# A change to a kernel

A Trainium2 kernel in raw Bass. Each change is traced through the code before it is run; then its result is given, and at the end why.

## The inputs

From the reference program:

~~~python
D_MODEL = 1024
BATCH = 1
SEQ = 512
DEPTH = 2
MEM_LEN = 256
Q_BLOCK = 128
MAX_GROUPS = 8
N_BRANCHES = 4
BRANCH_WIDTH = 256
MLA_HEADS = 4
MLA_NOPE = 64
MLA_ROPE = 32
MLA_V = 64
MLA_Q_RANK = 384
MLA_KV_RANK = 256
ROPE_THETA = 10000.0
SB_HEADS = 4
SB_HEAD_DIM = 64
FOX_HEADS = 4
FOX_HEAD_DIM = 64
MEM_HEADS = 4
MEM_HEAD_DIM = 64
MERGE_RANK = 128
RMS_EPS = 1e-6
LN_EPS = 1e-5
DEEPNORM_ALPHA = (2 * DEPTH) ** 0.25
DEEPNORM_BETA = (8 * DEPTH) ** -0.25
IN_SPLITS = (
    MLA_Q_RANK,
    MLA_KV_RANK,
    MLA_ROPE,
    3 * SB_HEADS * SB_HEAD_DIM,
    3 * FOX_HEADS * FOX_HEAD_DIM,
    FOX_HEADS,
    MEM_HEADS * MEM_HEAD_DIM,
    N_BRANCHES * BRANCH_WIDTH,
    MERGE_RANK,
)
IN_WIDTH = sum(IN_SPLITS)
HEAD_DIM = 64
GRID_W = 64
NQ_A = 4
NKV_A = 2
NQ_B = 4
NKV_B = 2
NH_C = 4
NQ_D = 4
NKV_D = 2
DIFF_DIM = HEAD_DIM // 2
BRANCH_W = 4 * HEAD_DIM
D_MIX = 4 * BRANCH_W
WINDOW = 128
NA_KH = 8
NA_KW = 16
EPS = 1e-6
NEG_INF = -1e30
_drawn_inputs = setup_inputs
def setup_inputs(seed=0):
    out = dict(first_inputs(seed))
    for name, value in second_inputs(seed + 1).items():
        if name != "x":
            out[name + "_2"] = value
    return out
def setup_inputs(seed=0):
    import zlib
    import numpy as np
    out = dict(_drawn_inputs(seed))
    spreads = {}
    factors = {'mem': 5.462,
     'mla_q_norm': 8.0,
     'mla_w_qb': 4.766,
     'mla_kv_norm': 8.0,
     'mla_w_kvb': 3.329,
     'fox_forget_bias': 3.524,
     'w_mem_kv': 5.187,
     'norm_g_2': 4.154,
     'qn_a_2': 8.0,
     'kn_a_2': 8.0,
     'sink_b_2': 8.0,
     'rpb_c_2': 8.0,
     'lam_q2_2': 4.734,
     'lam_k2_2': 8.0,
     'subln_d_2': 8.0,
     'final_g_2': 2.779}
    for name, (base, spread) in spreads.items():
        noise = np.random.default_rng([zlib.crc32(name.encode()), seed]).standard_normal(out[name].shape)
        drawn = base * np.exp(spread * noise) if base else spread * noise
        out[name] = __import__('jax').numpy.asarray(drawn.astype(out[name].dtype))
    for name, factor in factors.items():
        out[name] = (out[name] * factor).astype(out[name].dtype)
    return out
~~~

## The kernel

This version passes the check below. Parts that the changes do not touch are left out, as marked.

~~~python
import itertools
from contextlib import ExitStack
import numpy as np
import concourse.bass as bass
import concourse.mybir as mybir
F32 = mybir.dt.float32
F32R = mybir.dt.float32r
I32 = mybir.dt.int32
ALU = mybir.AluOpType
ACT = mybir.ActivationFunctionType
AXX = mybir.AxisListType.X
P = 128
S = 512
D = 1024
# ... lines 15 to 18 left out
CONST_COLS = {}
# ... lines 20 to 23 left out
def constants():
    parts = []
    at = 0
    def put(name, a):
        nonlocal at
        a = np.asarray(a, np.float32)
        if a.shape[0] < P:
            a = np.concatenate([a, np.zeros((P - a.shape[0], a.shape[1]), np.float32)])
        CONST_COLS[name] = (at, at + a.shape[1])
        at += a.shape[1]
        parts.append(a)
    p = np.arange(P)[:, None]
# ... lines 36 to 44 stand in the diff
    put("zero", np.zeros((P, 1)))
    ma, mb = np.zeros((P, 5)), np.zeros((P, 5))
# ... lines 47 to 68 left out
    qc, kc = p % 64, np.arange(64)[None, :]
# ... lines 70 to 88 left out
CONSTS = constants()
TABLES = rope_tables()
class Signal:
    def __init__(self, sem, step=1):
        self.sem, self.step, self.n, self.values = sem, step, 0, {}
    def mark(self, *keys, ends=()):
        self.n += self.step
        for k in keys:
            self.values[k] = self.n
        for use in ends:
            use.ended[self] = self.n
        return self.step
    def at(self, key):
        return self.values.get(key, 0)
class Counted:
    def then_inc(self, sem, n):
        return self
    def wait_ge(self, sem, n):
        return self
# ... lines 108 to 116 left out
    def wait_ge(self, signal, value):
        if self.seen.get(signal, 0) < value:
            self.seen[signal] = value
            self.e.wait_ge(signal.sem, value)
class Use:
    def __init__(self, slot, before):
        self.slot, self.before, self.ended = slot, before, {}
    def free(self):
        return self.before.ended.items() if self.before else ()
# ... lines 126 to 128 left out
    def take(self):
        assert not self.busy
        self.busy, self.latest = True, Use(self, self.latest)
        return self.latest
# ... lines 133 to 135 left out
    def take(self):
        return min((s for s in self.slots if not s.busy), key=lambda s: s.since).take()
GIVEN = itertools.count(1)
def give(*uses):
    for u in uses:
        u.slot.busy, u.slot.since = False, next(GIVEN)
# ... lines 142 to 151 left out
    if br in ("mla", "sb", "fox"):
# ... lines 153 to 164 left out
    return out
# ... lines 166 to 172 stand in the diff
        return 128 * (hi - lo) * (3.36 if s["br"] in ("mla", "fox") else 1.68)
    if k == "turn":
        lo, hi = keys_of(s["br"], s["i"])
        return 109 * (hi - lo)
# ... lines 177 to 183 left out
def weights_in_order():
    out = []
    for l in range(2):
        for name, c0, n in (("mq", 2212, 256), ("g3", 3236, 256)):
# ... lines 188 to 195 stand in the diff
        out += [("mga", 9, 128, l, 128 * m) for m in range(8)]
# ... lines 197 to 199 left out
        for br, o in (("A", 0), ("B", 768), ("C", 1536), ("D", 2560)):
# ... lines 201 to 206 left out
WEIGHTS = weights_in_order()
LOGS, TANHS, GATES = "natural_log_exp_and_others", "exp_and_others", "sigmoid_and_others"
FUNCTIONS = {"gate": (GATES,), "sqk": (GATES,), "qk": (LOGS, TANHS), "dqk": (LOGS, TANHS), "mtanh": (TANHS,)}
FUNCTIONS.update((k, (LOGS,)) for k in ("rroot", "qnormed", "dsquares", "norm_x", "rms1", "foxgate", "lambdas"))
def plan(known):
    steps, measured, table = [], {}, [None]
    def put(kind, **at):
        sets = FUNCTIONS.get(kind)
        if sets and table[0] not in sets:
            table[0] = sets[0]
            steps.append(Step("set", name=sets[0]))
        if kind == "table" and at["n"] == 12:
            table[0] = LOGS
        steps.append(Step(kind, **at))
        return steps[-1]
    banks = [Slot(i) for i in range(8)]
    ALL, G, OB = Ring(banks), Ring(banks[0:3]), Ring(banks[7:8])
    GR, AT = [ALL], Ring(banks[3:7])
    TM, TA = Ring([Slot(i) for i in range(3)]), Ring([Slot(i) for i in range(3, 6)])
# ... lines 226 to 239 left out
    def tick():
        for g in aside:
            next(g, None)
        if due:
            j, c = due.pop(0)
            put("cast", j=j, c=c)
            if not due:
                wload()
    def wnext(name):
        i = st["i"]
        assert WEIGHTS[i][0] == name, (WEIGHTS[i], name)
        if i == 0:
            wsplit()
        while due:
            tick()
        wsplit()
        st["i"] += 1
        return i
    def wdone(j):
        last = next(s for s in reversed(steps) if s.kind == "mm" and s["j"] == j)
        last.a["done"] = True
# ... lines 261 to 267 left out
    def gemm(mode, j, c0, c1, act, ks, n=S, tile=0, b=None, off=0, start=True):
        if b is None:
            b = GR[0].take()
        yield from pieces(ks, start=start, mode=mode, j=j, c0=c0, c1=c1, act=act, n=n, tile=tile, b=b, off=off)
        return b
# ... lines 273 to 284 left out
    def features(ep, i, src=()):
        for half in range(2):
# ... lines 287 to 290 left out
    def gate(name, ep, br, l):
        w = wnext(name)
        held = []
        for c in range(2):
            held.append((yield from gemm("fm", w, 128 * c, 128 * c + 128, ("x", ep), range(8))))
            if c == 0:
                yield
        u = U.take()
        put("gate", l=l, br=br, u=u, banks=held)
        give(*held)
        wdone(w)
        yield u
# ... lines 303 to 346 left out
        before, late = None, None
# ... lines 348 to 409 left out
        GR[0], AT.slots = (Ring(banks[0:2]), banks[2:7]) if tag[0] == "D" else (G, banks[3:7])
# ... lines 411 to 444 left out
        GR[0] = ALL
# ... lines 446 to 494 left out
    def mla_proj(l, box):
# ... lines 496 to 526 left out
        sq.append(TM.take())
        put("rawsquare", l=l, n=3, tm=sq[3])
        yield
# ... lines 530 to 603 stand in the diff
    def merge_term(l, m, n, w, k0, c0, first):
        b = yield from gemm("up", w, c0, c0 + 128, ("mr", l), (k0 + 2,))
        tm = TM.take()
# ... lines 607 to 639 left out
    for l in range(2):
# ... lines 641 to 648 left out
        box = {}
        tail = alongside(f"mem{l}", attention(l, "mem", softmax_front, out_gated(u, 6)), mla_proj(l, box))
        u_before, u, box = u, box["u"], {}
# ... lines 652 to 656 left out
        def sb_proj():
            yield from gate_into(box, "g1", "sb", l)
# ... lines 659 to 665 stand in the diff
        tail = alongside(f"sb{l}", attention(l, "sb", stick_front, out_gated(u, 2)), fox_proj(l, box), then(tail, u_before))
        u_before, u = u, box["u"]
# ... lines 668 to 768 left out
        tm = TM.take()
# ... lines 770 to 785 left out
        box, tail = {}, iter(())
# ... lines 787 to 804 left out
        def part(i, m, k, b=None):
            fresh = b is None
            return drain(gemm("tok2", first["w"], 512 * m, 512 * m + 512, ("yd", l, k), (k,), tile=i, b=b, start=fresh))
        for n, br in enumerate("ABCD"):
# ... lines 809 to 830 left out
        GR[0] = ALL
# ... lines 832 to 872 left out
def bcast(src, l, n, p=P):
    row = src[l:l + 1, 0:n]
    return bass.AP(row.tensor, row.offset, [[0, p], [1, n]])
def rows(src):
    return src.rearrange("(k p) c -> p k c", p=P)
# ... lines 878 to 881 left out
def build(nc, ctx, a, out):
    def sb(name, shape, dt=F32):
        return ctx.enter_context(nc.sbuf_tensor(name, shape, dt))
    cst = sb("cst", [P, CONSTS.shape[1]])
    xh, xl = sb("xh", [P, 8, S], F32R), sb("xl", [P, 8, S], F32R)
    yh, yl = sb("yh", [P, 8, S], F32R), sb("yl", [P, 8, S], F32R)
    wr = sb("wr", [P, 2, 2048])
    wh, wl = sb("wh", [P, 2, 2048], F32R), sb("wl", [P, 2, 2048], F32R)
    setA = sb("setA", [P, 5120])
    setB = sb("setB", [P, 4096])
    u = sb("u", [P, 2, 2, S])
    prob = sb("prob", [P, 3, 2048])
    tmp = sb("tmp", [P, 6, S])
    tmpz, nwt = sb("tmpz", [P, S]), sb("nwt", [P, S])
    tbias = sb("tbias", [P, 2, 896])
# ... lines 897 to 903 stand in the diff
    stats = sb("stats", [P, 4, 36])
    banks = [ctx.enter_context(nc.psum_tensor(f"pb{i}", [P, S], F32)) for i in range(8)]
    def C(name, p0=0, p1=P):
        lo, hi = CONST_COLS[name]
        return cst[p0:p1, lo:hi]
# ... lines 909 to 911 left out
    def bank(use):
        return banks[use.slot.i][:, :]
    def tm(use):
        return tmp[:, use.slot.i, :]
# ... lines 916 to 919 left out
    def sm(use, c, n=1):
# ... lines 921 to 924 left out
    xres = prob[:, 1:3, :].rearrange("p a (t c) -> p (a t) c", t=2)
# ... lines 926 to 938 stand in the diff
    grow = setA[:, 4 * D:5 * D]
    def raw(n):
# ... lines 941 to 953 stand in the diff
    SCALE = {"mla": float(96 ** -0.5)}
    names = {}
    def pcol(name, k=0, p0=0, p1=P, n=1):
        c0 = names[name] + k
        return par[p0:p1, c0:c0 + n]
    col = 0
# ... lines 960 to 964 left out
        return nc.dram_tensor(name, (S, D), F32, kind="Internal").ap().rearrange("(t p) c -> p t c", p=P)
# ... lines 966 to 971 left out
    feat, gemm, logit, turned, heado, aux = (signal(n) for n in ("feat", "gemm", "logit", "turned", "heado", "aux"))
# ... lines 973 to 987 stand in the diff
    def n_chunks(j):
# ... lines 989 to 995 stand in the diff
                return [((0, 2), (0, n), src[768 + 128 * s:896 + 128 * s, :].rearrange("(k p) c -> p k c", p=64),
# ... lines 997 to 1012 left out
        if name in ("mga", "mgb"):
            up = a["w_merge_up"][l].rearrange("p (n c) -> p n c", n=4)
            c, ns = slice(c0, c0 + n), MERGE_FIRST if name == "mga" else (2,)
            return ([((3 * k, 3 * k + 2), (0, n), rows(a["w_branch"][l, b][:, c]), (0, P)) for k, b in enumerate(ns)] +
# ... lines 1017 to 1023 stand in the diff
        if s.kind == "mm":
            LAST_READ[s["act"][0:2]] = s["b"]
    def tensor_program(e):
        w = Waits(e)
        def weights_ready(j, upto):
            c = (upto - 1) // 512
            w.wait_ge(w_lo, w_lo.at((j, c - c % 2)))
            if c:
                w.wait_ge(w_lo2, w_lo2.at((j, c - 1 + c % 2)))
        def act_ready(act):
# ... lines 1034 to 1050 left out
            elif what == "yd":
                w.wait_ge(a_lo, a_lo.at(("dsplit", act[1], act[2])))
        def heads_ready(l, br):
            if br == "mem":
                w.wait_ge(v_copy, v_copy.at(("head", l, br, "q", 1)))
                if l == 0:
                    w.wait_ge(a_copy, a_copy.at(("mkv", 0, 0, 1)))
                    w.wait_ge(v_copy, v_copy.at(("mkv", 0, 1, 1)))
# ... lines 1059 to 1065 stand in the diff
                w.wait_ge(v_copy, v_copy.at(("vturn", l, br)))
            else:
                if br == "fox":
                    w.wait_ge(v_fn, v_fn.at(("foxrow", l, 3)))
                w.wait_ge(v_copy, v_copy.at(("value", l, br, 2)))
                w.wait_ge(a_copy, a_copy.at(("value", l, br, 3)))
        for s in STEPS:
# ... lines 1073 to 1096 left out
            elif k == "mm":
                j, b, mode, n, tile = s["j"], s["b"], s["mode"], s["n"], s["tile"]
                c0, c1, act = s["c0"], s["c1"], s["act"]
                if s["first"]:
# ... lines 1101 to 1116 stand in the diff
                    elif mode == "up":
                        ps = bank(b)
                        lh, ll, rh, rl = h_[:, q, c0:c1], l_[:, q, c0:c1], mrh[:, :], mrl[:, :]
                    elif mode == "br":
                        r = 2 * act[2] + q - s["k0"]
# ... lines 1122 to 1130 stand in the diff
                    else:
                        ps = bank(b)[:, s["off"]:s["off"] + c1 - c0]
                        lh, ll, rh, rl = ah[:, q, tl], al[:, q, tl], h_[:, q, c0:c1], l_[:, q, c0:c1]
# ... lines 1134 to 1140 left out
            elif k in ("qk", "sqk"):
                l, br, c, i = s["l"], s["br"], s["c"], s["i"]
                lo, hi = keys_of(br, i)
# ... lines 1144 to 1147 left out
                q_, k_, _ = QKV[br]
                ti, tk = slice(128 * i, 128 * i + 128), slice(128 * lo, 128 * hi)
                for half, b in enumerate(s["b"]):
# ... lines 1151 to 1164 stand in the diff
                for b in s["b"]:
                    for g, v in b.free():
                        w.wait_ge(g, v)
                q_, k_, _ = QKV["D"]
                for r, b in enumerate(s["b"]):
                    rr = slice(32 * r, 32 * r + 32)
                    t = e.matmul(bank(b), q_[rr, c, 128 * i:128 * i + 128], k_[rr, :], start=True, stop=True,
                                 tile_position=(32 * r, 0))
# ... lines 1173 to 1212 left out
            elif k == "squares":
                b = s["b"]
                w.wait_ge(d_tail, d_tail.at("tail"))
# ... lines 1216 to 1218 left out
                w.wait_ge(a_fn, a_fn.at(("square", s["tm"])))
# ... lines 1220 to 1236 stand in the diff
                for g, v in b.free():
                    w.wait_ge(g, v)
                w.wait_ge(v_copy, v_copy.at(("pair", s["src"])))
# ... lines 1240 to 1257 left out
                t.then_inc(feat.sem, feat.mark(b, ends=(s["tm"],)))
    def scalar_program(e):
        w = Waits(e)
        def act(o, i, f, scale=1.0, bias=None, **kw):
            return e.activation(o, i, f, bias=C("zero", 0, i.shape[0]) if bias is None else bias, scale=scale, **kw)
        for s in STEPS:
# ... lines 1264 to 1297 left out
            elif k == "head" and s["part"] == "k":
# ... lines 1299 to 1301 left out
                if br == "fox":
                    w.wait_ge(p_fn, p_fn.at(("zeros", l)))
                    for half in range(2):
                        p0 = 64 * half
                        t = e.copy(QKV[br][1][p0:p0 + 64, 2 * c + half, :], bank(b)[p0:p0 + 64, :])
                        t.then_inc(a_copy.sem, a_copy.mark(ends=(b,)))
# ... lines 1308 to 1314 stand in the diff
                w.wait_ge(gemm, gemm.at(b))
                w.wait_ge(heado, heado.at(("heado", l, BEFORE[br], 1)))
                t = e.copy(QKV[br][2][:, i, :], bank(b)[:, 0:256])
                t.then_inc(a_copy.sem, a_copy.mark(("value", l, br, i), ends=(b,)))
# ... lines 1319 to 1324 left out
                    t.then_inc(a_fn.sem, a_fn.mark(("gate", s["u"], c)))
# ... lines 1326 to 1340 left out
                act(tm(s["tm"]), raw(s["n"]), ACT.Square).then_inc(a_fn.sem, a_fn.mark(("square", s["tm"])))
# ... lines 1342 to 1345 left out
                act(tm(s["tm"]), bank(s["b"]), ACT.Ln, 1.0 / s["dim"], C("eps6")).then_inc(a_fn.sem, a_fn.mark())
                w.wait_ge(a_fn, a_fn.n)
                act(tm(s["tm"]), tm(s["tm"]), ACT.Exp, -0.5).then_inc(a_fn.sem, a_fn.mark(("root", s["tm"])))
            elif k == "normed":
                for n in s["grp"]:
                    w.wait_ge(v_fn, v_fn.at(("normed", s["l"], n)))
                    if s["l"]:
                        w.wait_ge(gemm, gemm.at(LAST_READ["y", 0]))
                    else:
                        w.wait_ge(gemm, gemm.at(LAST_READ["mem",]))
# ... lines 1356 to 1384 stand in the diff
                act(e_, e_, ACT.Ln, bias=C("one", 0, 36)).then_inc(a_fn.sem, a_fn.mark(("foxgate", s["l"])))
            elif k == "mergeup":
# ... lines 1387 to 1389 left out
                e.copy(mrh[:, :], bank(s["b"])).then_inc(a_hi.sem, a_hi.mark(("mergeup", s["l"])))
# ... lines 1391 to 1549 left out
    def vector_program(e):
# ... lines 1551 to 1579 left out
        for s in STEPS:
# ... lines 1581 to 1590 left out
            elif k == "feat":
# ... lines 1592 to 1594 left out
                h_, l_ = (yh, yl) if ep == "mem" else (xh, xl)
                t = e.tensor_tensor(l_[at], bank(b).rearrange("p (k c) -> p k c", k=4), h_[at].bitcast(F32), ALU.subtract)
                t.then_inc(a_lo.sem, a_lo.mark(("feat", ep, i, half), ends=(b,)))
            elif k == "table":
                n = s["n"]
                magic = float(1.5 * 2 ** 23)
                if n == 0:
# ... lines 1602 to 1608 stand in the diff
                    if n % 4 == 0:
                        t = e.tensor_scalar(kk, ang, float(np.float32(1 / period)), magic, ALU.mult, ALU.add)
                        t.then_inc(v_fn.sem, v_fn.mark())
                        w.wait_ge(v_fn, v_fn.n)
                        e.tensor_scalar(kk, kk, magic, None, ALU.subtract).then_inc(v_fn.sem, v_fn.mark())
# ... lines 1614 to 1624 left out
                    t.then_inc(v_fn.sem, v_fn.mark("tables"))
# ... lines 1626 to 1675 left out
                    t.then_inc(v_fn.sem, v_fn.mark(("gate", s["u"]), ends=(b,)))
# ... lines 1677 to 1687 left out
            elif k in ("raw", "rawcopy"):
                w.wait_ge(gemm, gemm.at(s["b"]))
                t = e.tensor_copy(raw(s["n"]), bank(s["b"]))
                t.then_inc(v_copy.sem, v_copy.mark(("raw", s["l"], s["n"]), ends=(s["b"],)))
            elif k == "normed":
# ... lines 1693 to 1696 left out
                s["b"].ended[v_fn] = v_fn.n
# ... lines 1698 to 1757 stand in the diff
                t.then_inc(a_lo.sem, a_lo.mark(("mergeup", s["l"]), ends=(s["b"],)))
            elif k == "mterm":
# ... lines 1760 to 1762 left out
                if s["first"]:
                    w.wait_ge(heado, heado.at(("heado", l, "sb", 1)))
# ... lines 1765 to 1886 left out
                    t = e.scalar_tensor_tensor(d[:, dg], mask_cols("after", 384, 512), 1.0, d[:, dg], ALU.is_lt, ALU.mult)
# ... lines 1888 to 1929 left out
                t = e.tensor_scalar(tm(s["tm"]), bank(b), gain, None, ALU.mult)
# ... lines 1931 to 1941 left out
                e.tensor_tensor(src, src, tabs[:, 0, :], ALU.mult).then_inc(v_fn.sem, v_fn.mark(("turned", l, br, n)))
# ... lines 1943 to 2029 left out
                e.memset(QKV["fox"][0], 0.0).then_inc(p_fn.sem, p_fn.mark())
                w.wait_ge(p_fn, p_fn.n)
                e.memset(QKV["fox"][1], 0.0).then_inc(p_fn.sem, p_fn.mark(("zeros", l)))
# ... lines 2033 to 2067 left out
    def sync_program(e):
        w = Waits(e)
        def param(name, n, src, p0=0, p1=P):
            t = e.dma_start(par[p0:p1, names[name]:names[name] + n], src, allow_slow_non_contiguous=True)
            t.then_inc(d_par.sem, d_par.mark("par"))
        for s in STEPS:
# ... lines 2074 to 2080 left out
            elif k == "load":
                j, g = s["j"], d_w[s["j"] % 2]
                name, kc, n = WEIGHTS[j][0:3]
# ... lines 2084 to 2087 left out
                    w.wait_ge(w_hi, w_hi.at((j - 2, c)))
                v = wr[:, j % 2, 0:kc * n].rearrange("p (k c) -> p k c", k=kc)
# ... lines 2090 to 2096 stand in the diff
                    param(f"kvn{l}", 2, a["mla_kv_norm"][l].rearrange("(k p) -> p k", p=P))
                    for p0 in (0, 32):
                        param(f"fb{l}", 1, a["fox_forget_bias"][l].rearrange("(p o) -> p o", o=1), p0, p0 + 4)
# ... lines 2100 to 2113 left out
                t.then_inc(d_mem.sem, d_mem.mark("mem"))
            elif k == "mkvstore":
                n, x = s["n"], s["tm"]
                (w.wait_ge(v_copy, v_copy.at(("mkv", 1, 1, 1))) if n else w.wait_ge(a_copy, a_copy.at(("mkv", 1, 0, 1))))
                e.dma_start(mkv_scr[n], tm(x)).then_inc(d_mkvout.sem, d_mkvout.mark("mkv", ends=(x,)))
            elif k == "mkreload":
                w.wait_ge(heado, heado.at(("heado", 0, "mem", 1)))
# ... lines 2121 to 2133 stand in the diff
                w.wait_ge(p_fn, p_fn.at(("normed_x", l, i)))
                t = e.dma_start(XS[l + 1][:, i, :], xres[:, i, :])
                t.then_inc(d_store.sem, d_store.mark(("x", l + 1), ends=(x,)))
            elif k == "xstore2":
                l, i, x = s["l"], s["i"], s["x"]
                w.wait_ge(v_fn, v_fn.at(("sum", 0, i, 1) if l == 0 else ("rms2", 4, i)))
                t = e.dma_start(XS[l + 3][:, i, :], xres[:, i, :])
                t.then_inc(d_store.sem, d_store.mark(("x", l + 3), ends=(x,)))
# ... lines 2142 to 2148 stand in the diff
                    t = e.dma_start(tabs[:, q, :], a["tables"][ROT[br][1] + q])
                    t.then_inc(d_tab.sem, d_tab.mark((l, br)))
            elif k == "bias":
                l, h, g = s["l"], s["h"], d_bias[s["h"]]
                w.wait_ge(d_spread, d_spread.at("z"))
                w.wait_ge(heado, heado.at(("heado", 1, "mem", 1)))
# ... lines 2155 to 2206 left out
~~~

## The check

Each version is built for the chip and then run in the instruction-level simulator with its race detector on. The run must end, and the outputs must be finite and agree with the reference within bounds. A version can fail by a data race, a semaphore race, a deadlock, NaN or inf, wrong values, a read of memory that it has not written, or a refusal by the build. The simulator fills memory that was never written with NaN and refuses most reads of bytes that still belong to an earlier tile.

## Change 1, to the kernel above

~~~diff
--- before.py
+++ after.py
@@ -36,9 +36,7 @@
     c = np.arange(P)[None, :]
     put("ident", p == c)
     invf = (np.float64(10000.0) ** (-np.arange(0, 32, 2) / 32)).astype(np.float32)
-    col = np.zeros((P, 1), np.float32)
-    col[64:96, 0] = np.concatenate([invf, invf])
-    put("invf", col)
+    put("invf", np.tile(invf, 8)[:, None])
     put("eps6", np.full((P, 1), 1e-6))
     put("eps5", np.full((P, 1), 1e-5))
     put("one", np.ones((P, 1)))
@@ -166,7 +164,7 @@
 def cost_of(s):
     k = s.kind
     if k == "mm":
-        n = s["n"] if s["mode"] in ("fm", "fox", "up", "br") else s["c1"] - s["c0"] if s["mode"] != "kvv" else 256
+        n = s["n"] if s["mode"] in ("fm", "up", "br") else s["c1"] - s["c0"] if s["mode"] != "kvv" else 256
         return len(s["ks"]) * 3 * n * 0.451
     if k in ("qk", "sqk"):
         lo, hi = keys_of(s["br"], s["i"])
@@ -188,8 +186,8 @@
             out.append((name, 8, n, l, c0))
         if l == 0:
             out += [(f"mkv{j}{n}", 8, 256, j, 256 * n) for j in (1, 0) for n in range(2)]
-        out += [("cq0", 8, 256, l, 0), ("cq1", 8, 256, l, 256), ("ckr", 8, 160, l, 512), ("qb", 3, 384, l, 0),
-                ("kvb", 2, 512, l, 0), ("g0", 8, 256, l, 2468)]
+        out += [("cq0", 8, 256, l, 0), ("cq1", 8, 256, l, 256), ("ckr", 8, 256, l, 512), ("g0", 8, 256, l, 2468),
+                ("qb", 3, 384, l, 0), ("kvb", 2, 512, l, 0)]
         out += [(n, 8, 256, l, c) for n, c in (("g1", 2724), ("sbq", 672), ("sbk", 928), ("sbv", 1184), ("g2", 2980),
                                                ("fq", 1440), ("fk", 1696), ("fv", 1952))]
         out.append(("mr", 8, 128, l, 3492))
@@ -530,74 +528,66 @@
         w = wnext("ckr")
         yield from take_tile(w, 0)
         next(norm_q, None)
-        b = yield from gemm("fm", w, 64, 160, ("x", l), range(8))
+        b = yield from gemm("fm", w, 128, 256, ("x", l), range(8))
         put("krope", l=l, b=b)
         give(b)
         wdone(w)
         norm_kv = normed((3, 4), 256, "kvn")
         next(norm_kv)
         yield
+        g0 = gate("g0", l, "mla", l)
+        for x in g0:
+            if x is not None:
+                box["u"] = x
+            next(norm_kv, None)
+            yield
         w = wnext("qb")
-        held = None
-        for h in range(5):
-            if h < 4:
-                b = yield from gemm("fm", w, 96 * h, 96 * h + 96, ("nq", l), range(3))
-                tm = TM.take()
-                put("qb", l=l, h=h, b=b, tm=tm)
-                give(b)
-                tick()
-            if h == 0:
-                next(norm_kv, None)
-            b, t2 = GR[0].take(), TM.take()
-            put("rope1", l=l, h=h, src=held, b=b, tm=t2)
-            give(b, t2)
-            if held:
-                give(held)
-            held = tm if h < 4 else None
-            yield
-        wdone(w)
-        w = wnext("kvb")
-        for h in range(4):
-            b = yield from gemm("fm", w, 128 * h, 128 * h + 64, ("nkv", l), range(2))
-            put("knope", l=l, h=h, b=b)
+        for c in range(2):
+            b = yield from gemm("fm", w, 128 * c, 128 * c + 128, ("nq", l), range(3))
+            put("qnope", l=l, c=c, b=b)
             give(b)
             tick()
             yield
+        def turn_rope(part, src):
+            b, t2 = GR[0].take(), TM.take()
+            put("rope1", l=l, part=part, src=src, b=b, tm=t2)
+            give(b, t2)
+        b = yield from gemm("fm", w, 256, 384, ("nq", l), range(3))
+        tm = TM.take()
+        put("qb", l=l, b=b, tm=tm)
+        give(b)
+        wdone(w)
+        turn_rope("k", None)
+        yield
+        w = wnext("kvb")
+        for c in range(2):
+            b = yield from gemm("fm", w, 128 * c, 128 * c + 128, ("nkv", l), range(2))
+            put("knope", l=l, c=c, b=b)
+            give(b)
+            tick()
+            yield
+        turn_rope("q", tm)
+        give(tm)
         for i in range(4):
-            b = yield from gemm("kvv", w, 0, 256, ("nkv", l), range(2), tile=i)
+            b = yield from gemm("kvv", w, 256, 512, ("nkv", l), range(2), tile=i)
             put("mlav", l=l, i=i, b=b)
             give(b)
             yield
         wdone(w)
-        for x in gate("g0", l, "mla", l):
-            if x is not None:
-                box["u"] = x
-            yield
+        e_ = TM.take()
+        put("foxgate", l=l, e=e_)
+        give(e_)
     def gate_into(box, name, br, l):
         for x in gate(name, l, br, l):
             if x is not None:
                 box["u"] = x
             yield
-    def fox_weights(l):
-        tm = TM.take()
-        put("foxw", l=l, tm=tm)
-        for _ in range(4):
-            yield
-        put("foxsplit", l=l, tm=tm)
-        give(tm)
-        yield
     def fox_proj(l, box):
         yield from gate_into(box, "g2", "fox", l)
         put("zeros", l=l)
-        b = yield from gemm("fox", -1, 0, 36, ("x", l), range(8))
-        z, e_ = TM.take(), TM.take()
-        put("foxgate", l=l, b=b, z=z, e=e_)
-        give(b, z)
         for h in range(4):
-            put("foxrow", l=l, h=h, e=e_)
+            put("foxrow", l=l, h=h)
             yield
-        give(e_)
-        yield
         yield from proj_fm("fq", l, "fox", "q", l, True)
         yield from proj_fm("fk", l, "fox", "k", l, True)
         yield from proj_tok("fv", l, "fox", l)
@@ -659,7 +649,6 @@
             yield from proj_fm("sbq", l, "sb", "q", l, False)
             yield from proj_fm("sbk", l, "sb", "k", l, True)
             yield from proj_tok("sbv", l, "sb", l)
-            yield from fox_weights(l)
         tail = then(tail, u_before, f=(lambda: put("mkreload")) if l == 0 else None)
         tail = alongside(f"mla{l}", attention(l, "mla", softmax_front, out_gated(u, 0)), sb_proj(), tail)
         u_before, u, box = u, box["u"], {}
@@ -897,7 +886,7 @@
     tabs = sb("tabs", [P, 2, S])
     par = sb("par", [P, 32])
     small = sb("small", [P, 3, 32])
-    fwh, fwl = sb("fwh", [P, 8, 36], F32R), sb("fwl", [P, 8, 36], F32R)
+    fz = sb("fz", [36, S])
     mrh, mrl = sb("mrh", [P, S], F32R), sb("mrl", [P, S], F32R)
     lam, sub, qna8, nsink = sb("lam", [P, 2]), sb("sub", [P, 2]), sb("qna8", [P, 2]), sb("nsink", [P, 2, 4])
     ls = sb("ls", [P, 4])
@@ -926,13 +915,13 @@
     memt = prob[:, 0, :].rearrange("p (t c) -> p t c", t=2)
     zrow = setA[0:60, 2560:2816].rearrange("p (l c) -> p l c", l=2)
     lamt = setA[:, 2816:3072].rearrange("p (l f c) -> p l f c", l=2, f=4)
-    pos_i = setA[0:96, 0:512].bitcast(I32)
-    pos, ang, kk, red = (setA[0:96, 512 * i:512 * (i + 1)] for i in (1, 2, 3, 4))
-    cos1, sin1 = tabs[0:96, 0, :], tabs[0:96, 1, :]
+    pos_i = setA[:, 0:512].bitcast(I32)
+    pos, ang, kk, red = (setA[:, 512 * i:512 * (i + 1)] for i in (1, 2, 3, 4))
+    cos1, sin1 = tabs[:, 0, :], tabs[:, 1, :]
     tbf = tbias[:, :, :].rearrange("p a c -> p (a c)")
     mk = tbf[:, 0:512].rearrange("p (c s) -> p c s", c=2)
     mv = tbf[:, 512:1024].rearrange("p (c s) -> p c s", c=2)
-    kp = setB[0:96, 3584:4096]
+    kp = setB[:, 3584:4096]
     macc = setB[:, :].rearrange("p (m s) -> p m s", m=8)
     xacc = setA[:, 0:4 * D].rearrange("p (t c) -> p t c", t=4)
     lnp = setA[:, 0:2 * D].rearrange("p (g c) -> p g c", g=2)
@@ -941,13 +930,15 @@
         return setB[:, 1024 + 512 * n:1536 + 512 * n]
     wide_a = (setA[:, 0:2048].rearrange("p (c s) -> p c s", c=4), setA[:, 2048:4096].rearrange("p (c s) -> p c s", c=4),
               setA[:, 4096:5120].rearrange("p (t c) -> p t c", t=4))
+    q_rope = setA[:, 2048:3072].rearrange("p (c s) -> p c s", c=2)
+    k_rope = setA[:, 3072:3584]
     def narrow(reg, v0):
         return (reg[:, 0:1024].rearrange("p (c s) -> p c s", c=2), reg[:, 1024:2048].rearrange("p (c s) -> p c s", c=2),
                 reg[:, v0:v0 + 1024].rearrange("p (t c) -> p t c", t=4))
     def paired(reg):
         return (reg[:, 0:1024].rearrange("p (c s) -> p c s", c=2), reg[:, 1024:1536],
                 reg[:, 1536:2048].rearrange("p (t c) -> p t c", t=4))
-    QKV = {"mem": (narrow(setB, 3072)[0], mk, mv), "mla": wide_a, "sb": narrow(setB, 3072), "fox": wide_a,
+    QKV = {"mem": (narrow(setB, 3072)[0], mk, mv), "mla": (*narrow(setA, 4096)[0:2], wide_a[2]), "sb": narrow(setB, 3072), "fox": wide_a,
            "A": paired(setA), "B": paired(setB), "C": narrow(setA, 2048), "D": paired(setB)}
     biases = [setB[:, 2048 + 896 * h:2944 + 896 * h] if h < 2 else tbias[:, h - 2, :] for h in range(4)]
     ROT = {"A": ("rot16", 0), "B": ("rot32", 2), "D": ("rot16", 4)}
@@ -973,15 +964,15 @@
     w_hi, a_hi, a_copy, a_att, a_turn, a_fn = (signal(n) for n in ("w_hi", "a_hi", "a_copy", "a_att", "a_turn", "a_fn"))
     w_lo, a_lo, v_copy, v_att, v_turn, v_fn = (signal(n) for n in ("w_lo", "a_lo", "v_copy", "v_att", "v_turn", "v_fn"))
     w_lo2, y_lo, p_fn = (signal(n) for n in ("w_lo2", "y_lo", "p_fn"))
-    (d_cst, d_tail, d_mem, d_pos, d_par, d_lam, d_z, d_spread, d_mkvout, d_mkvin, d_fox, d_res, d_store, d_tab) = (
+    (d_cst, d_tail, d_mem, d_pos, d_par, d_lam, d_z, d_spread, d_mkvout, d_mkvin, d_res, d_store, d_tab) = (
         signal(n, 16) for n in ("d_cst", "d_tail", "d_mem", "d_pos", "d_par", "d_lam", "d_z", "d_spread", "d_mkvout",
-                                "d_mkvin", "d_fox", "d_res", "d_store", "d_tab"))
+                                "d_mkvin", "d_res", "d_store", "d_tab"))
     d_x = [signal(f"d_x{i}", 16) for i in range(4)]
     d_w = [signal(f"d_w{i}", 16) for i in range(2)]
     d_bias = [signal(f"d_bias{i}", 16) for i in range(4)]
     SIGNALS = [feat, gemm, logit, turned, heado, aux, w_hi, a_hi, a_copy, a_att, a_turn, a_fn, w_lo, a_lo, v_copy, v_att,
                v_turn, v_fn, w_lo2, y_lo, p_fn, d_cst, d_tail, d_mem, d_pos, d_par, d_lam, d_z, d_spread, d_mkvout,
-               d_mkvin, d_fox, d_res, d_store, d_tab, *d_x, *d_w, *d_bias]
+               d_mkvin, d_res, d_store, d_tab, *d_x, *d_w, *d_bias]
     def weights(j, lo=False):
         _, kc, n = WEIGHTS[j][0:3]
         return (wl if lo else wh)[:, j % 2, 0:kc * n].rearrange("p (k c) -> p k c", k=kc)
@@ -989,7 +980,6 @@
         return -(-WEIGHTS[j][1] * WEIGHTS[j][2] // 512)
     def pieces_of(j):
         name, kc, n, l, c0 = WEIGHTS[j]
-        m = c0 // n
         if j >= FIRST2 and name.startswith("wo2"):
             src = a["w_out_2"][l]
             if name == "wo2b":
@@ -1017,7 +1007,10 @@
                     [((3 * k + 2, 3 * k + 3), (0, n), up[:, b:b + 1, c], (0, P)) for k, b in enumerate(ns)])
         src = (a["w_mem_kv"] if name.startswith("mkv") else a["mla_w_qb"] if name == "qb" else
                a["mla_w_kvb"] if name == "kvb" else a["w_out"] if name == "wo" else a["w_in"])[l]
-        return [((0, kc), (0, n), rows(src[:, c0:c0 + n]), (0, P))]
+        at = {"ckr": [(0, 512, 128), (128, 2208, 32), (160, 2208, 32), (192, 640, 32), (224, 640, 32)],
+              "qb": [(64 * h, 96 * h, 64) for h in range(4)] + [(256 + 32 * h, 96 * h + 64, 32) for h in range(4)],
+              "kvb": [(64 * h + 256 * r, 128 * h + 64 * r, 64) for r in range(2) for h in range(4)]}
+        return [((0, kc), (to, to + m), rows(src[:, c:c + m]), (0, P)) for to, c, m in at.get(name, [(0, c0, n)])]
     FIRST2 = next(j for j, x in enumerate(WEIGHTS) if x[0] == "Ag")
     LAST_READ = {}
     for s in STEPS:
@@ -1059,7 +1052,8 @@
                 else:
                     w.wait_ge(d_mkvin, d_mkvin.at("v"))
             elif br == "mla":
-                w.wait_ge(v_fn, v_fn.at(("rope1", l, 4)))
+                w.wait_ge(v_fn, v_fn.at(("rope1", l, "q")))
+                w.wait_ge(v_copy, v_copy.at(("qnope", l, 1)))
                 w.wait_ge(a_copy, a_copy.at(("mlav", l, 3)))
             elif br in PAIRED:
                 w.wait_ge(v_fn, v_fn.at(("paired", l, br, 2)))
@@ -1101,16 +1095,12 @@
                     for g, v in b.free():
                         w.wait_ge(g, v)
                 act_ready(act)
-                if mode == "fox":
-                    w.wait_ge(a_lo, a_lo.at(("foxsplit", act[1])))
-                    h_, l_ = fwh, fwl
-                else:
-                    h_, l_ = weights(j), weights(j, True)
-                    weights_ready(j, s["ks"][-1] * WEIGHTS[j][2] + c1)
+                h_, l_ = weights(j), weights(j, True)
+                weights_ready(j, s["ks"][-1] * WEIGHTS[j][2] + c1)
                 ah, al = (yh, yl) if act[0] in ("mem", "nq", "nkv", "y", "y2", "yd") else (xh, xl)
                 for q in s["ks"]:
                     tl = slice(128 * tile, 128 * tile + 128)
-                    if mode in ("fm", "fox"):
+                    if mode == "fm":
                         r = q + (3 if act[0] == "nkv" else 0)
                         ps = bank(b)[0:c1 - c0, 0:n]
                         lh, ll, rh, rl = h_[:, q, c0:c1], l_[:, q, c0:c1], ah[:, r, 0:n], al[:, r, 0:n]
@@ -1122,9 +1112,8 @@
                         ps = bank(b)
                         lh, ll, rh, rl = h_[:, q, c0:c1], l_[:, q, c0:c1], yh[:, r, :], yl[:, r, :]
                     elif mode == "kvv":
-                        ps = bank(b)[:, 0:256].rearrange("p (h c) -> p h c", h=4)
-                        rh, rl = (x[:, q, :].rearrange("p (h r c) -> p h r c", h=4, r=2)[:, :, 1, :] for x in (h_, l_))
-                        lh, ll = yh[:, 3 + q, tl], yl[:, 3 + q, tl]
+                        ps = bank(b)[:, 0:256]
+                        lh, ll, rh, rl = yh[:, 3 + q, tl], yl[:, 3 + q, tl], h_[:, q, c0:c1], l_[:, q, c0:c1]
                     elif mode == "tok2":
                         ps = bank(b)
                         lh, ll, rh, rl = yh[:, 6 + q, tl], yl[:, 6 + q, tl], h_[:, q, c0:c1], l_[:, q, c0:c1]
@@ -1151,14 +1140,19 @@
                     r = slice(64 * half, 64 * half + 64)
                     if br in ("A", "B"):
                         lhs, rhs = q_[r, c, ti], k_[r, tk]
-                    elif br == "mla":
-                        lhs, rhs = q_[0:96, 2 * c + half, ti], k_[0:96, 2 * c + half, tk]
                     elif br == "fox":
                         lhs, rhs = q_[:, 2 * c + half, ti], k_[:, 2 * c + half, tk]
                     else:
                         lhs, rhs = q_[r, c, ti], k_[r, c, tk]
-                    t = e.matmul(bank(b)[:, 0:128 * (hi - lo)], lhs, rhs, start=True, stop=True)
-                    t.then_inc(logit.sem, logit.mark(b))
+                    t = e.matmul(bank(b)[:, 0:128 * (hi - lo)], lhs, rhs, start=True, stop=br != "mla")
+                    if br != "mla":
+                        t.then_inc(logit.sem, logit.mark(b))
+                if br == "mla":
+                    for half, b in enumerate(s["b"]):
+                        r = slice(64 + 32 * half, 96 + 32 * half)
+                        t = e.matmul(bank(b)[:, 0:128 * (hi - lo)], q_rope[r, c, ti], k_rope[r, tk], start=False, stop=True,
+                                     tile_position=(64 + 32 * half, 0))
+                        t.then_inc(logit.sem, logit.mark(b))
             elif k == "dqk":
                 l, c, i = s["l"], s["c"], s["i"]
                 heads_ready(l, "D")
@@ -1220,17 +1214,17 @@
                 t = e.matmul(bank(b), C("ones"), tm(s["tm"]), start=s["first"], stop=s["last"])
                 t.then_inc(aux.sem, aux.mark(b, ends=(s["tm"],)))
             elif k == "rope1":
-                h, b = s["h"], s["b"]
+                b = s["b"]
                 w.wait_ge(d_tail, d_tail.at("tail"))
                 for g, v in b.free():
                     w.wait_ge(g, v)
-                if h == 0:
+                if s["part"] == "k":
                     w.wait_ge(a_copy, a_copy.at(("krope", s["l"])))
                     src = kp
                 else:
                     w.wait_ge(v_copy, v_copy.at(("qb", s["src"])))
-                    src = tm(s["src"])[0:96, :]
-                t = e.matmul(bank(b)[0:96, :], C("rot16", 0, 96)[:, 0:96], src, start=True, stop=True)
+                    src = tm(s["src"])
+                t = e.matmul(bank(b), C("rot16"), src, start=True, stop=True)
                 t.then_inc(aux.sem, aux.mark(b))
             elif k == "rope2":
                 b = s["b"]
@@ -1308,7 +1302,7 @@
                 else:
                     if br == "sb":
                         w.wait_ge(y_lo, y_lo.at(("normed", l, 4)))
-                        w.wait_ge(v_fn, v_fn.at(("rope1", l, 4)))
+                        w.wait_ge(v_fn, v_fn.at(("rope1", l, "q")))
                     e.copy(QKV[br][1][:, c, :], bank(b)).then_inc(a_copy.sem, a_copy.mark(ends=(b,)))
             elif k == "value" and s["i"] % 2:
                 l, br, i, b = s["l"], s["br"], s["i"], s["b"]
@@ -1356,29 +1350,23 @@
                     e.copy(yh[:, n, :], raw(n)).then_inc(a_hi.sem, a_hi.mark(("normed", s["l"], n)))
             elif k == "krope":
                 w.wait_ge(gemm, gemm.at(s["b"]))
-                t = e.copy(kp, bank(s["b"])[0:96, :])
+                t = e.copy(kp, bank(s["b"]))
                 t.then_inc(a_copy.sem, a_copy.mark(("krope", s["l"]), ends=(s["b"],)))
             elif k == "knope":
                 w.wait_ge(gemm, gemm.at(s["b"]))
                 w.wait_ge(d_spread, d_spread.at("z"))
-                t = e.copy(QKV["mla"][1][0:64, s["h"], :], bank(s["b"])[0:64, :])
+                t = e.copy(QKV["mla"][1][:, s["c"], :], bank(s["b"]))
                 t.then_inc(a_copy.sem, a_copy.mark(ends=(s["b"],)))
             elif k == "mlav":
                 w.wait_ge(gemm, gemm.at(s["b"]))
                 t = e.copy(QKV["mla"][2][:, s["i"], :], bank(s["b"])[:, 0:256])
                 t.then_inc(a_copy.sem, a_copy.mark(("mlav", s["l"], s["i"]), ends=(s["b"],)))
-            elif k == "foxsplit":
-                w.wait_ge(d_fox, d_fox.at(s["l"]))
-                if s["l"]:
-                    w.wait_ge(gemm, gemm.at(("fox", 0)))
-                src = tm(s["tm"])[:, 0:288].rearrange("p (k c) -> p k c", k=8)
-                e.copy(fwh[:, :, :], src).then_inc(a_hi.sem, a_hi.mark(("foxsplit", s["l"])))
             elif k == "foxgate":
-                z, e_ = tm(s["z"])[0:36, :], tm(s["e"])[0:36, :]
+                e_ = tm(s["e"])[0:36, :]
                 for g, v in s["e"].free():
                     w.wait_ge(g, v)
                 w.wait_ge(v_fn, v_fn.at(("foxz", s["l"])))
-                act(e_, z, ACT.Abs).then_inc(a_fn.sem, a_fn.mark())
+                act(e_, fz[:, :], ACT.Abs).then_inc(a_fn.sem, a_fn.mark())
                 w.wait_ge(a_fn, a_fn.n)
                 act(e_, e_, ACT.Exp, -1.0).then_inc(a_fn.sem, a_fn.mark())
                 w.wait_ge(a_fn, a_fn.n)
@@ -1602,7 +1590,7 @@
                     w.wait_ge(d_pos, d_pos.at("pos"))
                     e.tensor_copy(pos, pos_i).then_inc(v_fn.sem, v_fn.mark())
                     w.wait_ge(v_fn, v_fn.n)
-                    e.tensor_scalar(ang, pos, C("invf", 0, 96), None, ALU.mult).then_inc(v_fn.sem, v_fn.mark())
+                    e.tensor_scalar(ang, pos, C("invf"), None, ALU.mult).then_inc(v_fn.sem, v_fn.mark())
                 w.wait_ge(v_fn, v_fn.n)
                 if n < 12:
                     period = TWO_PI * (1 << 22, 1 << 11, 1)[n // 4]
@@ -1698,60 +1686,57 @@
                 for q, n in enumerate(s["grp"]):
                     t = e.scalar_tensor_tensor(raw(n), raw(n), pcol(f"{s['gain']}{l}", q), x, ALU.mult, ALU.mult)
                     t.then_inc(v_fn.sem, v_fn.mark(("normed", l, n), ends=(s["tm"],)))
+            elif k == "krope":
+                l = s["l"]
+                w.wait_ge(gemm, gemm.at(s["b"]))
+                t = e.tensor_scalar(fz[:, :], bank(s["b"])[0:36, :], pcol(f"fb{l}", 0, 0, 36), None, ALU.add)
+                t.then_inc(v_fn.sem, v_fn.mark(("foxz", l), ends=(s["b"],)))
+            elif k == "qnope":
+                w.wait_ge(gemm, gemm.at(s["b"]))
+                w.wait_ge(v_fn, v_fn.at("tables"))
+                t = e.tensor_copy(QKV["mla"][0][:, s["c"], :], bank(s["b"]))
+                t.then_inc(v_copy.sem, v_copy.mark(("qnope", s["l"], s["c"]), ends=(s["b"],)))
             elif k == "qb":
                 w.wait_ge(gemm, gemm.at(s["b"]))
                 for g, v in s["tm"].free():
                     w.wait_ge(g, v)
-                t = e.tensor_copy(tm(s["tm"])[0:96, :], bank(s["b"])[0:96, :])
+                t = e.tensor_copy(tm(s["tm"]), bank(s["b"]))
                 t.then_inc(v_copy.sem, v_copy.mark(("qb", s["tm"]), ends=(s["b"],)))
             elif k == "rope1":
-                l, h, b, t2 = s["l"], s["h"], s["b"], tm(s["tm"])[0:96, :]
-                src = tm(s["src"])[0:96, :] if h else kp
+                l, part, b, t2 = s["l"], s["part"], s["b"], tm(s["tm"])
+                src = kp if part == "k" else tm(s["src"])
                 w.wait_ge(aux, aux.at(b))
                 for g, v in s["tm"].free():
                     w.wait_ge(g, v)
                 w.wait_ge(v_fn, v_fn.at("tables"))
-                e.tensor_tensor(t2, bank(b)[0:96, :], sin1, ALU.mult).then_inc(v_fn.sem, v_fn.mark(ends=(b,)))
+                e.tensor_tensor(t2, bank(b), sin1, ALU.mult).then_inc(v_fn.sem, v_fn.mark(ends=(b,)))
                 e.tensor_tensor(src, src, cos1, ALU.mult).then_inc(v_fn.sem, v_fn.mark())
                 w.wait_ge(v_fn, v_fn.n)
-                if h == 0:
-                    for q in range(4):
-                        t = e.tensor_tensor(QKV["mla"][1][64:96, q, :], src[64:96, :], t2[64:96, :], ALU.add)
-                        t.then_inc(v_fn.sem, v_fn.mark(("rope1", l, h), ends=(s["tm"],)))
+                if part == "k":
+                    t = e.tensor_tensor(k_rope[64:128, :], kp[64:128, :], t2[64:128, :], ALU.add)
+                    t.then_inc(v_fn.sem, v_fn.mark(("rope1", l, "k"), ends=(s["tm"],)))
                 else:
-                    t = e.tensor_tensor(QKV["mla"][0][0:96, h - 1, :], src, t2, ALU.add)
-                    t.then_inc(v_fn.sem, v_fn.mark(("rope1", l, h), ends=(s["tm"], s["src"])))
-            elif k == "foxw":
-                for g, v in s["tm"].free():
-                    w.wait_ge(g, v)
-                e.memset(tm(s["tm"])[:, 0:288], 0.0).then_inc(v_fn.sem, v_fn.mark(("foxw", s["l"])))
-            elif k == "foxsplit":
-                w.wait_ge(a_hi, a_hi.at(("foxsplit", s["l"])))
-                src = tm(s["tm"])[:, 0:288].rearrange("p (k c) -> p k c", k=8)
-                t = e.tensor_tensor(fwl[:, :, :], src, fwh[:, :, :].bitcast(F32), ALU.subtract)
-                t.then_inc(a_lo.sem, a_lo.mark(("foxsplit", s["l"]), ends=(s["tm"],)))
+                    for c in range(2):
+                        r = slice(64 * c, 64 * c + 64)
+                        t = e.tensor_tensor(q_rope[64:128, c, :], src[r, :], t2[r, :], ALU.add)
+                        t.then_inc(v_fn.sem, v_fn.mark(("rope1", l, "q"), ends=(s["tm"], s["src"])))
             elif k == "foxgate":
-                l, z, e_ = s["l"], tm(s["z"])[0:36, :], tm(s["e"])[0:36, :]
-                w.wait_ge(gemm, gemm.at(s["b"]))
-                for g, v in s["z"].free():
-                    w.wait_ge(g, v)
-                t = e.tensor_scalar(z, bank(s["b"])[0:36, :], pcol(f"fb{l}", 0, 0, 36), None, ALU.add)
-                t.then_inc(v_fn.sem, v_fn.mark(("foxz", l), ends=(s["b"],)))
+                l, e_ = s["l"], tm(s["e"])[0:36, :]
                 w.wait_ge(a_fn, a_fn.at(("foxgate", l)))
-                e.scalar_tensor_tensor(z, z, 0.0, e_, ALU.min, ALU.subtract).then_inc(v_fn.sem, v_fn.mark())
+                e.scalar_tensor_tensor(e_, fz[:, :], 0.0, e_, ALU.min, ALU.subtract).then_inc(v_fn.sem, v_fn.mark())
                 w.wait_ge(v_fn, v_fn.n)
-                t = e.tensor_tensor_scan(e_, z, z, 0.0, ALU.add, ALU.bypass)
-                t.then_inc(v_fn.sem, v_fn.mark(("foxsum", l), ends=(s["z"],)))
+                t = e.tensor_tensor_scan(fz[:, :], e_, e_, 0.0, ALU.add, ALU.bypass)
+                t.then_inc(v_fn.sem, v_fn.mark(("foxsum", l), ends=(s["e"],)))
             elif k == "foxrow":
-                l, h, e_ = s["l"], s["h"], tm(s["e"])[0:36, :]
+                l, h = s["l"], s["h"]
                 w.wait_ge(v_fn, v_fn.at(("foxsum", l)))
                 w.wait_ge(p_fn, p_fn.at(("zeros", l)))
                 fa, fb = CONST_COLS["foxa"][0], CONST_COLS["foxb"][0]
                 p0 = 64 * (1 - h % 2)
                 for dst, n in ((QKV["fox"][0], 0), (QKV["fox"][1], 1 + h)):
-                    t = e.tensor_scalar(dst[p0:p0 + 36, h, :], e_, cst[0:36, fa + n:fa + n + 1],
+                    t = e.tensor_scalar(dst[p0:p0 + 36, h, :], fz[:, :], cst[0:36, fa + n:fa + n + 1],
                                         cst[0:36, fb + n:fb + n + 1], ALU.mult, ALU.add)
-                    t.then_inc(v_fn.sem, v_fn.mark(("foxrow", l, h), ends=(s["e"],)))
+                    t.then_inc(v_fn.sem, v_fn.mark(("foxrow", l, h)))
             elif k == "mergeup":
                 w.wait_ge(a_hi, a_hi.at(("mergeup", s["l"])))
                 t = e.tensor_tensor(mrl[:, :], bank(s["b"]), mrh[:, :].bitcast(F32), ALU.subtract)
@@ -2090,7 +2075,7 @@
                 for (k0, k1), (c0, c1), src, (p0, p1) in pieces_of(j):
                     e.dma_start(v[p0:p1, k0:k1, c0:c1], src).then_inc(g.sem, g.mark(j))
             elif k == "begin2":
-                e.dma_start(pos_i, bcast(a["positions"], 0, S, 96)).then_inc(d_pos.sem, d_pos.mark("pos"))
+                e.dma_start(pos_i, bcast(a["positions"], 0, S)).then_inc(d_pos.sem, d_pos.mark("pos"))
                 w.wait_ge(v_fn, v_fn.at("par"))
                 for l in range(2):
                     param(f"qn{l}", 3, a["mla_q_norm"][l].rearrange("(k p) -> p k", p=P))
@@ -2121,13 +2106,6 @@
                 w.wait_ge(d_mkvout, d_mkvout.at("mkv"))
                 e.dma_start(tbf[:, 0:512], mkv_scr[0]).then_inc(d_mkvin.sem, d_mkvin.mark())
                 e.dma_start(tbf[:, 512:1024], mkv_scr[1]).then_inc(d_mkvin.sem, d_mkvin.mark("v"))
-            elif k == "foxw":
-                l = s["l"]
-                w.wait_ge(v_fn, v_fn.at(("foxw", l)))
-                dst = tm(s["tm"])[:, 0:288].rearrange("p (k c) -> p k c", k=8)
-                for p0 in (0, 32):
-                    t = e.dma_start(dst[:, :, p0:p0 + 4], rows(a["w_in"][l][:, 2208:2212]), allow_slow_non_contiguous=True)
-                    t.then_inc(d_fox.sem, d_fox.mark(l))
             elif k == "xstore":
                 l, i, x = s["l"], s["i"], s["x"]
                 w.wait_ge(v_fn, v_fn.at(("normed_x", l, i)))
@@ -2142,7 +2120,7 @@
             elif k == "tabs":
                 l, br = s["l"], s["br"]
                 if br == "A":
-                    w.wait_ge(v_fn, v_fn.at(("turned", 0, "D", 2) if l else ("rope1", 1, 4)))
+                    w.wait_ge(v_fn, v_fn.at(("turned", 0, "D", 2) if l else ("rope1", 1, "q")))
                 else:
                     w.wait_ge(v_fn, v_fn.at(("turned", l, "A" if br == "B" else "B", 2)))
                 for q in range(2):
~~~

### Trace

1. Hunks, in order.
   - `invf` becomes `np.tile(invf, 8)`, 128 rows.
   - The cost line drops "fox".
   - Weight order becomes ckr (256 wide), g0, qb, kvb.
   - `mla_proj` is rewritten, foxgate moves into it, and `fox_weights` goes.
   - `fz` [36, 512] replaces `fwh`/`fwl`.
   - Position tables and `kp` widen to 128 partitions.
   - `q_rope` and `k_rope` are new, and MLA q/k become narrow.
   - `d_fox` goes, and column maps are added for ckr, qb and kvb.
   - PE: new head waits, kvv columns, two-part MLA logits, a full-width rotation.
   - ACT: krope, knope, foxgate. DVE: krope, qnope, rope1, foxgate, foxrow. SP: positions, and foxw removed.

2. Constants and tables. invf has 16 values; times 8 gives 128 rows. `pos_i` is DMAed to all 128 partitions, and `pos`, `ang`, `kk`, `red`, `cos1`, `sin1` widen alike. Table lines 1614 to 1624 are left out. `C("rot16")` at full size is 128x128; the old slice had to rotate 64:96 within itself, and branch D also uses it as "rot16". Its builder is left out.

3. Weights. ckr is 8*256 = 2048, exactly one `wr` half. Its pieces fill 0:128, 128:160, 160:192, 192:224 and 224:256 with no gap. Column 2208 starts the four forget weights, so 2208:2240 also brings 28 mem-q columns. qb fills 4*64 + 4*32 = 384; kvb fills 8*64 = 512. Call order is ckr, g0, qb, kvb, which meets the assertion in `wnext`.

4. Is each head in its rows? The krope gemm takes columns 128:256, so 192:256 lands on rows 64:128: two copies of the rope key. q rope head h is at row 32h; for c, rows 64c:64c+64 go to `q_rope[64:128, c]`, so the slice at 64+32*half is head 2c+half. knope c=0 holds heads 0 and 1, c=1 heads 2 and 3. Values are columns 256:512, head-major. The mapping is right.

5. Do the regions overlap? q is 0:1024, k 1024:2048, `q_rope` 2048:3072, `k_rope` 3072:3584, v 4096:5120. They are disjoint.
   `ang` and `kk` occupy 1024:2048, where ACT now writes knope with waits only on `gemm` and `d_spread`. Could it overtake the tables? qnope on DVE waits `v_fn.at("tables")` before its v_copy increment. With G's three banks the takes run qnope0=a, qnope1=b, qb=c, rope k=a, knope0=b, so PE's `b.free()` waits for qnope1's v_copy, and ACT waits for that gemm. This covers it if no other taker intervenes.
   `lamt` overlaps `q_rope` c=1, but the old k region covered those columns too. `zrow` sits on partitions 0:60, clear of `q_rope`.

6. Layer 1 reuse of `setA`. qnope waits `gemm`; the trn2 TensorE completes matmuls in order, as the Trainium skill's TensorE page says, so layer 0's fox matmuls are over. `lnp` readers precede the layer 1 features that every such gemm needs.

7. Rope trips. Part k: PE waits `a_copy` krope, DVE waits `aux`, writes t2 and kp*cos, waits `v_fn.n`, then adds 64:128. Part q: PE waits `("qb", src)`; DVE overwrites src only after `aux`. The adds read two inputs starting together at 0 or 64, so quadrants agree. The q mark follows the k mark on v_fn, so `heads_ready` on "q" covers both; `mlav` 3 follows both knope copies on a_copy, and qnope 1 is awaited. The sb key and `tabs` waits are renamed to "q", the last rope read.

8. MLA logits. The first pair runs `start=True, stop=False` on rows 0:64 and 64:128 into two banks; the second accumulates K=32 at row tiles 64 and 96, a form that dqk already uses. `logit` is incremented only on the second matmul. Each bank has one group, so `first_mm` clears nothing foreign. Bank 0 receives different row tiles, (0:64) then (64:96). The PSUM page puts row-tile ordering on software; however, rope half 0 needs row group 2, which nope half 1 occupies, and nope half 0 was issued before that. On this reading the risk is small.

9. Fox gate. `fz` = bank rows 0:36 plus bias. Rows 4:31 now hold mem-q projections, not zeros, but are finite; `ma`/`mb` begin as zeros and the old rows also carried a nonzero log-sigmoid sum there, so those coefficients must already neutralise them. ACT waits foxz, DVE waits a_fn foxgate, e_ is read before the scan writes `fz`, with `v_fn.n` waited between, and foxrow waits foxsum. Layer 1's rewrite of `fz` follows on DVE, after ACT's old read was awaited. The removed foxsplit and d_fox waits guarded only removed buffers. Does the bias read precede `d_par`? The q normalisation, which needs `pcol`, is emitted before krope; its wait lines are left out.

10. krope's bank. ACT does `e.copy(kp, bank(s["b"]))`, DVE `e.tensor_scalar(fz[:, :], bank(s["b"])[0:36, :], ...)`. Each waits only `gemm.at(b)`; nothing orders the two reads. On silicon the PSUM page counts simultaneous ACT and DVE reads of one bank and quadrant as a collision. As memory accesses they are read and read, writing different tiles, and both marks end b, so the next PE writer waits for both.

11. Pools. g0 is taken while c=0's bank is held and `norm_kv` advances; three G banks leave room. `norm_kv` gets one `next` call before g0 and one for each item that g0 yields, these defaulting to None. U holds mem and mla, two slots as before. TM holds qb's tile plus t2. `fz` costs 2048 B against 2304 B freed.

12. Weighing. No value error, missing producer, cycle or space fault is found. The riskiest new access is the unordered pair of bank reads in step 10; no line orders them, and the pass rests on a read-read pair not being a memory race, while the later write is closed by `ends=(s["b"],)` on both engines. The next risk is knope over `kk`, closed by the chain of step 5. A pass is forecast, with a data race on the krope bank as the main alternative.

Verdict before the run: it passes the check (chance of passing: 62 in 100).

### Result

The version failed with a data race.

~~~text
PsumBankConflict: PSUM bank conflict (core 0): Activation READ(pb0) and the earlier DVE READ(pb0) both use PSUM bank 0, partitions 0-31, and nothing orders them: the earlier instruction is DVE instruction #113 and engine Activation is only synchronized with DVE instructions through #111.
Prior Instruction I-9637 : DVE TensorScalarPtr wait:S[gemm]>=18 out=[dt.float32@fz_set:[[512, 36], [1, 512]]] in=[dt.float32@pb0_set:[[512, 36], [1, 512]], dt.float32@par_set+5:[[32, 36], [1, 1]]] op0=AluOpType.add reverse0=False op1=AluOpType.bypass reverse1=False apply_transpose=False is_tensor_scalar_addr=False is_scalar_tensor_tensor=False is_tensor_tensor_scan=False negate_second_output=False  update:S[v_fn]++1
Current Instruction I-12923 : ACT TensorCopy wait:S[gemm]>=18 out=[dt.float32@setB_set+3584:[[4096, 128], [1, 512]]] in=[dt.float32@pb0_set:[[512, 128], [1, 512]]]  update:S[a_copy]++1
~~~

## Trying a fix

Step 10 names this fault: DVE #113 is the `fz` read of pb0, and Activation, synchronized only through #111, copies the same bank to `kp`. A repair can order these two reads; a wait on `foxz` before the ACT copy does. No other printed step splits a bank so.

~~~diff
--- before.py
+++ after.py
@@ -1351,4 +1351,5 @@
             elif k == "krope":
                 w.wait_ge(gemm, gemm.at(s["b"]))
+                w.wait_ge(v_fn, v_fn.at(("foxz", s["l"])))
                 t = e.copy(kp, bank(s["b"]))
                 t.then_inc(a_copy.sem, a_copy.mark(("krope", s["l"]), ends=(s["b"],)))
~~~

The DVE read increments `v_fn` with key `foxz` on completion, so ACT starts its copy afterwards. DVE needs only `gemm` at that step and nothing from ACT's copy, so no cycle arises. Both marks still end the bank, and no buffer is added. The remaining risk is a fault not yet reached, chiefly the two-part MLA logits, which write one bank from different row tiles, or values from the remapped weights. Chance of passing: 72 in 100.

The patched version passed the check.

The run confirms that a wait on `foxz` before ACT's copy orders the two reads; nothing was run on a chip. The patch cures the fault and keeps the change whole. It gives up the overlap of the two reads, and the copy into `kp` now always comes second. A wait in DVE's branch on the `krope` mark of `a_copy` would order them too. The row tiles of step 8 stay as they were.

## Why change 1 failed

The deciding rule is that two engines on one PSUM bank and the same 32-partition quadrant need an order between them, reads against reads included; the check applies it, and the PSUM page of the Trainium skill agrees. Before the change the rope key's bank had one reader, ACT, and the forget gate had its own bank, read by DVE.

A chip would be exposed too: that page reports ScalarE-read with VectorE-read raising `PSUM_COLLISION`, with mostly wrong data, when the accesses coincide. Both wait on the same semaphore value and on nothing from each other, so they can overlap; not run on a chip.

The trace in hindsight. Step 10 found the exact pair and said "nothing orders the two reads", then discounted it: "As memory accesses they are read and read". That read-read is exempt was assumed, although step 10 itself cited the page's statement that simultaneous ACT and DVE reads collide. Step 12 then let the pass rest on that assumption, although it named the right bank as the main alternative. `ends=(s["b"],)` on both engines protects only the next PE writer, never one reader from the other.

Step 8 leaned on "On this reading the risk is small", with no line beyond queue order between the two row tiles into one bank. Its remark that `dqk` already uses this form is false for the accumulation: `dqk` places its matmuls by `tile_position` with `start=True` and gives each its own bank, so it is no precedent for adding into a bank from a second row tile. Those matmuls stand unchanged in the patched version, so the check does not object to them; the chip is not settled by that. The knope copy over `kk` from step 5 is unchanged too and runs clean, but ACT's waits on `v_fn` in its `normed` branch also hold it behind earlier DVE work, so the run does not test that step's argument alone.

To carry over. When a change gives a PSUM bank a second reading engine, look for an order between the two reads, by a wait of one on the other or by a chain of waits through another engine; a shared wait on the matmul, or both readers releasing the bank to its next writer, does not order them, and read against read on one bank and quadrant counts as a conflict.
